# A change to a kernel

A Trainium2 kernel in Tile. Each change is traced through the code before it is run; then its result is given, and at the end why.

## The inputs

From the reference program:

~~~python
D_MODEL = 1024
BATCH = 1
SEQ = 512
DEPTH = 2
MEM_LEN = 256
BLOCK_Q = 128
H_A = 8
DH_A = 64
DC_A = 128
H_IDX = 8
DH_IDX = 64
TOPK_MAX = 256
H_SB = 8
DH_SB = 64
C_CONV = 512
CONV_W = 3
W_A = H_A * DH_A
W_SB = H_SB * DH_SB
W_BRANCH = 512
N_BRANCH = 3
H_X = 4
DH_X = 128
D_FF = 2816
N_BUCKETS = 32
MAX_DISTANCE = 128
DN_ALPHA = (2 * DEPTH) ** 0.25
DN_BETA = (8 * DEPTH) ** -0.25
LN_EPS = 1e-5
N_LN = 4
SPLITS = (W_A, DC_A, H_IDX * DH_IDX, DH_IDX, H_IDX, W_SB, W_SB, W_SB,
          C_CONV, C_CONV, C_CONV, D_MODEL, D_MODEL, D_MODEL)
P_TOTAL = sum(SPLITS)
kernel_name = "hybrid_dsa_stickbreak_shortconv_gated"
_drawn_inputs = setup_inputs
def setup_inputs(seed: int = 0) -> dict:
    key = jax.random.key(seed)
    ks = jax.random.split(key, 20)
    n = jax.random.normal
    f32 = jnp.float32
    return {
        "x": n(ks[0], (BATCH, SEQ, D_MODEL), f32),
        "mem": n(ks[1], (BATCH, MEM_LEN, D_MODEL), f32),
        "ln_g": 1.0 + 0.01 * n(ks[2], (DEPTH, N_LN, D_MODEL), f32),
        "ln_b": 0.01 * n(ks[3], (DEPTH, N_LN, D_MODEL), f32),
        "ffn_w_in": n(ks[4], (DEPTH, 2, D_MODEL, 2 * D_FF), f32) * D_MODEL ** -0.5,
        "ffn_w_out": n(ks[5], (DEPTH, 2, D_FF, D_MODEL), f32) * (D_FF ** -0.5 * DN_BETA),
        "w_mix_in": n(ks[6], (DEPTH, D_MODEL, P_TOTAL), f32) * D_MODEL ** -0.5,
        "b_gate": 0.01 * n(ks[7], (DEPTH, N_BRANCH, D_MODEL), f32),
        "kv_norm_g": 1.0 + 0.01 * n(ks[8], (DEPTH, DC_A), f32),
        "w_uk": n(ks[9], (DEPTH, H_A, DH_A, DC_A), f32) * DH_A ** -0.5,
        "w_uv": n(ks[10], (DEPTH, H_A, DC_A, DH_A), f32) * DC_A ** -0.5,
        "conv_w": n(ks[11], (DEPTH, CONV_W, C_CONV), f32) * CONV_W ** -0.5,
        "w_branch": n(ks[12], (DEPTH, N_BRANCH, W_BRANCH, D_MODEL), f32) * W_BRANCH ** -0.5,
        "w_mix_out": n(ks[13], (DEPTH, D_MODEL, D_MODEL), f32) * (D_MODEL ** -0.5 * DN_BETA),
        "xa_wq": n(ks[14], (DEPTH, D_MODEL, H_X * DH_X), f32) * D_MODEL ** -0.5,
        "xa_wkv": n(ks[15], (DEPTH, D_MODEL, 2 * H_X * DH_X), f32) * D_MODEL ** -0.5,
        "xa_wo": n(ks[16], (DEPTH, H_X * DH_X, D_MODEL), f32) * ((H_X * DH_X) ** -0.5 * DN_BETA),
        "rel_bias": 0.1 * n(ks[17], (N_BUCKETS, H_A), f32),
    }
def setup_inputs(seed=0):
    import zlib
    import numpy as np
    out = dict(_drawn_inputs(seed))
    spreads = {}
    factors = {'b_gate': 8.0, 'kv_norm_g': 8.0, 'rel_bias': 8.0}
    for name, (base, spread) in spreads.items():
        noise = np.random.default_rng([zlib.crc32(name.encode()), seed]).standard_normal(out[name].shape)
        drawn = base * np.exp(spread * noise) if base else spread * noise
        out[name] = __import__('jax').numpy.asarray(drawn.astype(out[name].dtype))
    for name, factor in factors.items():
        out[name] = (out[name] * factor).astype(out[name].dtype)
    return out
~~~

## The kernel

This version passes the check below.

~~~python
import math
from contextlib import ExitStack
import concourse.bass as bass
import concourse.tile as tile
from concourse import mybir
from concourse._compat import with_exitstack
F32 = mybir.dt.float32
F32R = mybir.dt.float32r
AF = mybir.ActivationFunctionType
OP = mybir.AluOpType
AX = mybir.AxisListType
DEPTH, S, D, M = 2, 512, 1024, 256
DFF = 2816
NJ = DFF // 128
NT = S // 128
KD = D // 128
H = 8
HX = 4
EPS = 1e-5
ALPHA = (2 * DEPTH) ** 0.25
IDX_SCALE = (8 ** -0.5) * (64 ** -0.5)
TOPK = 128
FAR = 1e30
LOW = 1e38
TAKEN = -3e38
CUT = -2e38
SKEW = 384
@with_exitstack
def trunk_kernel(ctx: ExitStack, tc: tile.TileContext, x_in, xt_in, mem_in, ln_g, ln_b, ffn_in, ffn_out,
                 mix_in, b_gate, kv_g, w_u, conv_w, branch, mix_out, xa_q, xa_k, xa_v, xa_o,
                 rel_bias, onehot, out):
    nc = tc.nc
    V, A, G, PE = nc.vector, nc.scalar, nc.gpsimd, nc.tensor
    consts = ctx.enter_context(tc.tile_pool(name="consts", bufs=1))
    big = ctx.enter_context(tc.tile_pool(name="big", bufs=1))
    wp = ctx.enter_context(tc.tile_pool(name="wp", bufs=1))
    ar = ctx.enter_context(tc.tile_pool(name="ar", bufs=1))
    small = ctx.enter_context(tc.tile_pool(name="small", bufs=8))
    psum = ctx.enter_context(tc.tile_pool(name="psum", bufs=1, space=bass.MemoryType.PSUM))
    dram = ctx.enter_context(tc.tile_pool(name="dram", bufs=1, space=bass.MemoryType.DRAM))
    NBUF = {"A": 28, "B": 14, "C": 8, "D": 4, "T": 4, "G": 3}
    NBANK = {"Z": 2, "O": 2, "X": 2, "P": 2}
    def sb(tag, dt=F32, shape=(128, 512)):
        return ar.tile(list(shape), dt, name=f"a{tag}", tag=tag, bufs=NBUF[tag])
    def pair(tag, shape=(128, 512)):
        return sb(tag, F32R, shape), sb(tag, F32R, shape)
    def bank(tag, shape=(128, 512)):
        return psum.tile(list(shape), F32, name=f"p{tag}", tag=tag, bufs=NBANK[tag])
    def sm(n=1, tag="s1"):
        return small.tile([128, n], F32, name=tag, tag=tag, bufs=8 if tag in ("mx", "sums", "m8") else 4)
    def f(ap):
        return ap.bitcast(F32)
    def mm3(o, lhs, rhs, start, stop, late_rhs=False):
        lh, ll = lhs
        rh, rl = rhs
        PE.matmul(o, lh, rh, start=start, stop=False)
        if late_rhs:
            PE.matmul(o, ll, rh, start=False, stop=False)
            PE.matmul(o, lh, rl, start=False, stop=stop)
        else:
            PE.matmul(o, lh, rl, start=False, stop=False)
            PE.matmul(o, ll, rh, start=False, stop=stop)
    def split(dst, src):
        h, l = dst
        A.copy(h, src)
        V.tensor_sub(l, src, f(h))
    def cut(hl, *idx):
        return tuple(t[idx] for t in hl)
    def load_unit(src):
        st = wp.tile([128, 1024], F32, name="wst", tag="wst", bufs=2)
        nc.sync.dma_start(st, src)
        return st
    def unit_pieces(src, n):
        st = wp.tile([128, 1024], F32, name="wst", tag="wst", bufs=2)
        hl = [wp.tile([128, 1024], F32R, name=t, tag=t, bufs=4) for t in ("wh", "wl")]
        for i in range(n):
            c = (slice(None), slice(i * 1024 // n, (i + 1) * 1024 // n))
            nc.sync.dma_start(st[c], src[c])
            split(cut(hl, *c), st[c])
            yield hl
    def unit(src, ahead=3000):
        with tc.high_priority(offset=ahead):
            st = load_unit(src)
            h = wp.tile([128, 1024], F32R, name="wh", tag="wh", bufs=4)
            l = wp.tile([128, 1024], F32R, name="wl", tag="wl", bufs=4)
            A.copy(h, st)
            V.tensor_sub(l, st, f(h))
        return h, l
    ident = consts.tile([128, 128], F32, name="ident")
    G.memset(ident, 0.0)
    G.affine_select(out=ident, in_=ident, pattern=[[-1, 128]], compare_op=OP.not_equal, fill=1.0,
                    base=0, channel_multiplier=1)
    lowmask = consts.tile([128, 128], F32, name="lowmask")
    G.memset(lowmask, 0.0)
    G.affine_select(out=lowmask, in_=lowmask, pattern=[[-1, 128]], compare_op=OP.is_ge, fill=LOW,
                    base=0, channel_multiplier=1)
    neghalf = consts.tile([128, 4], F32, name="neghalf")
    G.memset(neghalf, -0.5)
    bg = consts.tile([128, DEPTH, 3, KD], F32, name="bg")
    nc.gpsimd.dma_start(bg, b_gate)
    G.tensor_scalar(bg, bg, 0.5, None, op0=OP.mult)
    cw = consts.tile([128, DEPTH, 3, 4], F32, name="cw")
    nc.gpsimd.dma_start(cw, conv_w)
    kvg = consts.tile([128, DEPTH, 128], F32, name="kvg")
    nc.gpsimd.dma_start(kvg, bass.AP(tensor=kv_g.tensor, offset=kv_g.offset,
                                     ap=[[0, 128], [128, DEPTH], [1, 128]]))
    X = {}
    def load_x():
        for tb in range(NT):
            for hf in range(2):
                X[tb, hf] = sb("A")
                nc.scalar.dma_start(X[tb, hf], x_in[tb * 128:(tb + 1) * 128, hf * 512:(hf + 1) * 512])
    xT = {}
    def new_xT():
        xT["h"] = big.tile([128, KD, S], F32R, name="xTh", tag="xTh")
        xT["l"] = big.tile([128, KD, S], F32R, name="xTl", tag="xTl")
    def build_xT(tb, tag="X"):
        for c2 in range(2):
            p = bank(tag, (128, 4, 128))
            for i in range(4):
                PE.transpose(p[:, i, :], X[tb, c2][:, i * 128:(i + 1) * 128], ident)
            s = (slice(None), slice(4 * c2, 4 * c2 + 4), slice(tb * 128, (tb + 1) * 128))
            split((xT["h"][s], xT["l"][s]), p)
    def proj(ps, w, t0=0, n=S):
        for k in range(KD):
            mm3(ps[:, t0:t0 + n], cut(w, slice(None), slice(k * 128, (k + 1) * 128)),
                (xT["h"][:, k, t0:t0 + n], xT["l"][:, k, t0:t0 + n]), k == 0, k == KD - 1)
    def proj_first(blocks):
        for t0 in (0, 256):
            for ps, w in blocks:
                proj(ps, w, t0, 256)
    vdr = dram.tile([H, 128, SKEW], F32, name="vdr")
    vrow = dram.tile([H, SKEW], F32, name="vrow")
    def bias_rows():
        oh = sb("T")[:32, :SKEW]
        nc.gpsimd.dma_start(oh, onehot)
        ohr = sb("T", F32R)[:32, :SKEW]
        V.tensor_copy(ohr, oh)
        rb = sb("T")[:32, :128]
        G.memset(rb, 0.0)
        nc.gpsimd.dma_start(rb[:, :H], rel_bias)
        rbs = cut(pair("G"), slice(0, 32), slice(0, 128))
        split(rbs, rb)
        p = bank("X")
        for i in range(2):
            PE.matmul(p[:, :SKEW], rbs[i], ohr, start=i == 0, stop=i == 1)
        t = sb("T")
        A.copy(t[:H, :SKEW], p[:H, :SKEW])
        far = sm(1, "far")
        V.tensor_copy(far[:H], t[:H, 0:1])
        V.tensor_scalar(t[:H, :SKEW], t[:H, :SKEW], far[:H], -1.0, op0=OP.subtract, op1=OP.mult)
        nc.gpsimd.dma_start(vrow, t[:H, :SKEW])
        nc.gpsimd.dma_start(vdr, vrow[:, None, :].to_broadcast([H, 128, SKEW]))
    def ln_load(l, i):
        gb = []
        for src in (ln_g, ln_b):
            for hf in range(2):
                t = sb("T")
                nc.scalar.dma_start(t, bass.AP(tensor=src.tensor, offset=src.offset + (l * 4 + i) * D + hf * 512,
                                               ap=[[0, 128], [1, 512]]))
                gb.append(t)
        return gb
    def resid(tb, hf, ps, coef, st):
        V.scalar_tensor_tensor(X[tb, hf], ps, coef, X[tb, hf], op0=OP.mult, op1=OP.add)
        V.bn_stats(st[:, hf, :], X[tb, hf])
    def layer_norm(tb, st, gb, final, tag="X"):
        mv = sm(2, "mv")
        V.bn_aggr(mv, st)
        rs = sm(1, "rs")
        G.tensor_scalar(rs, mv[:, 1:2], EPS / (ALPHA * ALPHA), None, op0=OP.add)
        G.tensor_tensor(rs, rs, neghalf[:, :1], op=OP.pow)
        for hf in range(2):
            c = slice(hf * 512, (hf + 1) * 512)
            V.scalar_tensor_tensor(X[tb, hf], X[tb, hf], mv[:, 0:1], gb[hf], op0=OP.subtract, op1=OP.mult)
            V.scalar_tensor_tensor(X[tb, hf], X[tb, hf], rs, gb[2 + hf], op0=OP.mult, op1=OP.add)
            if final:
                nc.scalar.dma_start(out[tb * 128:(tb + 1) * 128, c], X[tb, hf])
        if not final:
            build_xT(tb, tag)
    def out_blocks(lhs, src, coef, l, i):
        nu = len(lhs) // 2
        gb = ln_load(l, i)
        new_xT()
        ws = [[unit(src(hf, u)) for u in range(nu)] for hf in range(2)]
        for tb in range(NT):
            st = small.tile([128, 2, 6], F32, name="st", tag="st", bufs=6)
            for hf in range(2):
                acc = bank("PZOX"[tb])
                for j in range(2 * nu):
                    mm3(acc, cut(lhs[j], slice(None), slice(tb * 128, (tb + 1) * 128)),
                        cut(ws[hf][j // 2], slice(None), slice(j % 2 * 512, (j % 2 + 1) * 512)),
                        j == 0, j == 2 * nu - 1)
                resid(tb, hf, acc, coef, st)
            layer_norm(tb, st, gb, False, "XPOX"[tb])
    def out_product(lhs, src, coef, l, i, hold, final=False):
        n = len(lhs)
        nu = n // 2
        sts = [small.tile([128, 2, 6], F32, name="st", tag="st", bufs=6) for _ in range(NT)]
        def step(acc, tb, u, w):
            for i2 in range(2):
                j = 2 * u + i2
                mm3(acc, cut(lhs[j], slice(None), slice(tb * 128, (tb + 1) * 128)),
                    cut(w, slice(None), slice(i2 * 512, (i2 + 1) * 512)), j == 0, j == n - 1)
        for hf in range(2):
            if hf == 1:
                gb = ln_load(l, i)
            accs = [bank("ZZOO"[tb]) for tb in range(NT)]
            held = []
            for u in range(nu):
                w = unit(src(hf, u))
                if hf == 1 and u >= nu - hold:
                    held.append((u, w))
                    continue
                for tb in range(NT):
                    step(accs[tb], tb, u, w)
            if hf == 1 and not final:
                new_xT()
            for tb in range(NT):
                for u, w in held:
                    step(accs[tb], tb, u, w)
                resid(tb, hf, accs[tb], coef, sts[tb])
                if hf == 1:
                    layer_norm(tb, sts[tb], gb, final, "PXXX"[tb])
    def glu(j, pa, pb, gT):
        t = sb("G")
        A.activation(t, pa, AF.Silu)
        V.tensor_mul(t, pb, t)
        tag = "A" if j < 10 else "B" if j < 17 else "C" if j < 21 else "D"
        gT.append(pair(tag))
        split(gT[j], t)
    def ffn(l, k, final=False, pre=None):
        gT = []
        first = []
        for j in range(2):
            for ab in range(2):
                first.append((bank("PZ"[j]), pre.pop(0) if pre else unit(ffn_in[l, k, j, ab])))
        proj_first(first)
        for j in range(2):
            glu(j, first[2 * j][0], first[2 * j + 1][0], gT)
        for j in range(2, NJ):
            ps = []
            for ab in range(2):
                w = unit(ffn_in[l, k, j, ab])
                ps.append(bank("P"))
                proj(ps[-1], w)
            glu(j, ps[0], ps[1], gT)
            if l == 0 and k == 0 and j == 5:
                load_x()
            if l == 0 and k == 0 and j == 4:
                bias_rows()
        out_product(gT, lambda hf, u: ffn_out[l, k, hf, u], 0.5 / ALPHA, l, 3 * k, 4, final)
    xsp = dram.tile([NT, 2, 128, 512], F32, name="xsp")
    def pack_q(tag, ps, t0=0):
        out = []
        for hp in range(2):
            t = sb(tag, F32R)
            r, o = slice(hp * 64, hp * 64 + 64), slice(64 - hp * 64, 128 - hp * 64)
            A.copy(t[r, t0:], ps[r, t0:])
            V.tensor_sub(t[o, t0:], ps[r, t0:], f(t[r, t0:]))
            out.append(t)
        return out
    def low_rows(tag, src, high, hp):
        t = sb(tag, F32R)
        r, o = slice(hp * 64, hp * 64 + 64), slice(64 - hp * 64, 128 - hp * 64)
        G.memset(f(t[o, :]), 0.0)
        V.tensor_sub(t[r, :], src[r, :], f(high[r, :]))
        return t
    def dot64(o, q, kd, kl, c0, W):
        PE.matmul(o, q[:, c0:c0 + 128], kd[:, :W], start=True, stop=False)
        PE.matmul(o, q[:, c0:c0 + 128], kl[:, :W], start=False, stop=True)
    def transposed(P, kb):
        n = (4 - kb) * 128
        pt = bank("X")
        for qb in range(kb, 4):
            PE.transpose(pt[:, (qb - kb) * 128:(qb - kb + 1) * 128], P[qb][:, kb * 128:(kb + 1) * 128], ident)
        pT = pair("D")
        split(cut(pT, slice(None), slice(0, n)), pt[:, :n])
        return cut(pT, slice(None), slice(0, n))
    def mixer(l):
        for tb in range(NT):
            for hf in range(2):
                nc.scalar.dma_start(xsp[tb, hf], X[tb, hf])
                del X[tb, hf]
        def block(i, t0=0):
            w = unit(mix_in[l, i])
            ps = bank("P")
            proj(ps, w, t0, S - t0)
            return ps
        first = [(bank(t), unit(mix_in[l, i])) for t, i in (("P", 0), ("P", 1), ("Z", 6), ("Z", 7))]
        proj_first(first)
        yc, ya, yb, acc = [], [], [], {}
        def conv_in(pcc, pch):
            c = sb("G")
            A.copy(c, pcc)
            z = small.tile([128, S + 4], F32, name="zc", tag="zc", bufs=1)
            G.memset(z[:, :2], 0.0)
            V.tensor_mul(z[:, 2:S + 2], pch, c)
            return z
        def conv(j):
            z = z0 if j == 0 else conv_in(block(6 + 3 * j), block(7 + 3 * j))
            y = sb("G")
            A.activation(y, z[:, 2:S + 2], AF.Copy, scale=cw[:, l, 2, j:j + 1])
            V.scalar_tensor_tensor(y, z[:, 1:S + 1], cw[:, l, 1, j:j + 1], y, op0=OP.mult, op1=OP.add)
            V.scalar_tensor_tensor(y, z[:, 0:S], cw[:, l, 0, j:j + 1], y, op0=OP.mult, op1=OP.add)
            pcb = block(8 + 3 * j)
            V.tensor_mul(y, pcb, y)
            yc.append(pair("A"))
            split(yc[j], y)
        z0 = conv_in(first[2][0], first[3][0])
        raw = sb("T")
        A.copy(raw, first[0][0])
        pt = bank("X", (128, 4, 128))
        for b in range(4):
            PE.transpose(pt[:, b, :], raw[:, b * 128:(b + 1) * 128], ident)
        cn = sb("T", shape=(128, 4, 128))
        ss = sm(4, "ss")
        for b in range(4):
            A.activation(cn[:, b, :], pt[:, b, :], AF.Square, accum_out=ss[:, b:b + 1])
        rk = sm(4, "rk")
        G.tensor_scalar(rk, ss, 1.0 / 128, EPS, op0=OP.mult, op1=OP.add)
        G.tensor_tensor(rk, rk, neghalf, op=OP.pow)
        for b in range(4):
            V.scalar_tensor_tensor(cn[:, b, :], pt[:, b, :], rk[:, b:b + 1], kvg[:, l, :], op0=OP.mult,
                                   op1=OP.mult)
        ck = pair("A", (128, 4, 128))
        split(ck, cn)
        pt = bank("X")
        for b in range(4):
            PE.transpose(pt[:, b * 128:(b + 1) * 128], cn[:, b, :], ident)
        ckT = pair("A")
        split(ckT, pt)
        pik = first[1][0]
        raw = sb("T")
        A.copy(raw, pik)
        ikd, ikl = pair("D")
        for o in (0, 64):
            s = (slice(o, o + 64), slice(None))
            A.copy(ikd[s], pik[0:64, :])
            V.tensor_sub(ikl[s], pik[0:64, :], f(ikd[s]))
        pt = bank("X", (128, 4, 128))
        for b in range(4):
            PE.transpose(pt[:, b, :], raw[:, b * 128:(b + 1) * 128], ident)
        iw = small.tile([128, 4, 8], F32, name="iw", tag="iw", bufs=2)
        A.activation(iw, pt[:, :, 64:72], AF.Copy, scale=IDX_SCALE)
        scores = big.tile([128, 1152], F32, name="scores", tag="scores")
        sc = {1: scores[:, 0:256], 2: scores[:, 256:640], 3: scores[:, 640:1152]}
        for p in range(4):
            iq = pack_q("B", block(2 + p, 128), 128)
            for hp in range(2):
                h = 2 * p + hp
                for qb in (1, 2, 3):
                    W = (qb + 1) * 128
                    z = bank("Z")
                    dot64(z[:, :W], iq[hp], ikd, ikl, qb * 128, W)
                    r = sb("T")
                    A.activation(r[:, :W], z[:, :W], AF.Relu)
                    wcol = iw[:, qb, h:h + 1]
                    if h == 0:
                        V.tensor_scalar(sc[qb][:, :W], r[:, :W], wcol, None, op0=OP.mult)
                    else:
                        V.scalar_tensor_tensor(sc[qb][:, :W], r[:, :W], wcol, sc[qb][:, :W],
                                               op0=OP.mult, op1=OP.add)
        for qb in (1, 2, 3):
            d = slice(qb * 128, (qb + 1) * 128)
            V.tensor_sub(sc[qb][:, d], sc[qb][:, d], lowmask)
        def topk_rounds(r0, r1):
            for r in range(r0, r1):
                for qb in (1, 2, 3):
                    W = (qb + 1) * 128
                    m8 = sm(8, "m8")
                    V.max(m8, sc[qb][:, :W])
                    V.match_replace(out=sc[qb][:, :W], in_to_replace=m8, in_values=sc[qb][:, :W],
                                    imm_value=TAKEN)
                    if r == TOPK // 8 - 1:
                        V.tensor_scalar(sc[qb][:, :W], sc[qb][:, :W], CUT, FAR, op0=OP.is_gt, op1=OP.mult)
        def sb_proj(p):
            q = pack_q("B", block(18 + 3 * p))
            pk = block(19 + 3 * p)
            kd = [sb("B", F32R) for _ in range(2)]
            kl = []
            for hp in range(2):
                r = slice(hp * 64, hp * 64 + 64)
                for o in (hp, 1 - hp):
                    A.copy(kd[hp][o * 64:o * 64 + 64, :], pk[r, :])
                kl.append(low_rows("B", pk, kd[hp], hp))
            pv = block(20 + 3 * p)
            vr = sb("G")
            A.copy(vr, pv)
            pt = bank("X", (128, 4, 128))
            for b in range(4):
                PE.transpose(pt[:, b, :], vr[:, b * 128:(b + 1) * 128], ident)
            vt = []
            for hp in range(2):
                t = sb("B", F32R, (128, 4, 128))
                r, o = slice(hp * 64, hp * 64 + 64), slice(64 - hp * 64, 128 - hp * 64)
                A.copy(t[:, :, r], pt[:, :, r])
                V.tensor_sub(t[:, :, o], pt[:, :, r], f(t[:, :, r]))
                vt.append(t)
            yb.append(pair("A"))
            return q, kd, kl, vt
        def sb_weights(pr, hp):
            q, kd, kl, vt = pr
            P = []
            for qb in range(4):
                W = (qb + 1) * 128
                d = slice(qb * 128, W)
                z = bank("Z")
                dot64(z[:, :W], q[hp], kd[hp], kl[hp], qb * 128, W)
                m = sb("T")
                A.activation(m[:, :W], z[:, :W], AF.Sigmoid, scale=-0.125)
                s = sb("C")
                A.activation(s[:, :W], z[:, :W], AF.Sigmoid, scale=0.125)
                for t, fill in ((m, 1.0), (s, 0.0)):
                    G.affine_select(out=t[:, d], in_=t[:, d], pattern=[[-1, 128]], compare_op=OP.is_gt,
                                    fill=fill, base=0, channel_multiplier=1)
                mr = m[:, :W][:, ::-1]
                V.tensor_tensor_scan(mr, mr, mr, 1.0, op0=OP.mult, op1=OP.bypass)
                ins = V.tensor_mul(s[:, :W - 1], s[:, :W - 1], m[:, 1:W])
                P.append(s)
            return P, ins
        def sb_values(pr, p, hp, P):
            r, o = slice(hp * 64, hp * 64 + 64), slice(64 - hp * 64, 128 - hp * 64)
            po = bank("O")
            pT = transposed(P, 0)
            for kb in range(4):
                cur, pT = pT, transposed(P, kb + 1) if kb < 3 else None
                for i in range(2):
                    PE.matmul(po[:, kb * 128:], pr[3][hp][:, kb, :], cur[i], start=kb == 0 and i == 0,
                              stop=kb == 3 and i == 1)
            t = sb("T")
            A.copy(t[r, :], po[o, :])
            V.tensor_add(t[r, :], po[r, :], t[r, :])
            split(cut(yb[p], r, slice(None)), t[r, :])
        def open_gate(b, j, tag="G"):
            pg = block(34 + 8 * b + j)
            g = sb(tag)
            A.activation(g, pg, AF.Tanh, scale=0.5, bias=bg[:, l, b, j:j + 1])
            return g
        def gate(b, j, ys, w, i, g=None):
            g = g or open_gate(b, j)
            pb = bank("P")
            for k in range(4):
                mm3(pb, cut(w, slice(None), slice(i * 512 + k * 128, i * 512 + (k + 1) * 128)), ys[k],
                    k == 0, k == 3)
            if j in acc:
                V.scalar_tensor_tensor(g, g, 1.0, pb, op0=OP.add, op1=OP.mult)
                V.tensor_add(acc[j], acc[j], g)
            else:
                acc[j] = sb("A")
                V.scalar_tensor_tensor(acc[j], g, 1.0, pb, op0=OP.add, op1=OP.mult)
        def gates(b, jp, ys, early={}):
            w = unit(branch[l, jp, b])
            for i in range(2):
                gate(b, 2 * jp + i, ys, w, i, early.get(2 * jp + i))
        pend = None
        for st in range(8):
            p, hp = divmod(st, 2)
            if hp == 0:
                pr = sb_proj(p)
            P, ins = sb_weights(pr, hp)
            if st < 4:
                conv(st)
            else:
                gates(2, st - 4, yc)
            if pend:
                sb_values(*pend)
            pend = (pr, p, hp, P)
            with tc.issue_after(ins.ins):
                topk_rounds(2 * st, 2 * st + 2)
        sb_values(*pend)
        w_st = load_unit(w_u[l])
        ukd = [sb("B", F32R) for _ in range(2)]
        ukl = []
        wuv = pair("B")
        for hp in range(2):
            r, o = slice(hp * 64, hp * 64 + 64), slice(64 - hp * 64, 128 - hp * 64)
            for o2 in (r, o):
                A.copy(ukd[hp][o2, :], w_st[r, 0:512])
            ukl.append(low_rows("B", w_st[:, 0:512], ukd[hp], hp))
        split(wuv, w_st[:, 512:])
        def dsa_weights(qa, p, hp):
            h = 2 * p + hp
            rows = slice(hp * 64, hp * 64 + 64)
            toep = small.tile([128, 256], F32, name="toep", tag="toep", bufs=2)
            nc.scalar.dma_start(toep, bass.AP(tensor=vdr.tensor, offset=vdr.offset + h * 128 * SKEW + 128,
                                              ap=[[SKEW - 1, 128], [1, 256]]))
            pq = bank("Z")
            c = slice(p * 128, (p + 1) * 128)
            PE.matmul(pq, ukd[hp][:, c], qa[hp], start=True, stop=False)
            PE.matmul(pq, ukl[hp][:, c], qa[hp], start=False, stop=True)
            ql = pair("B")
            A.activation(ql[0], pq, AF.Copy, scale=-0.125)
            V.scalar_tensor_tensor(ql[1], pq, -0.125, f(ql[0]), op0=OP.mult, op1=OP.subtract)
            P = []
            for qb in range(4):
                W = (qb + 1) * 128
                z = bank("Z")
                mm3(z[:, :W], cut(ql, slice(None), slice(qb * 128, W)), cut(ckT, slice(None), slice(0, W)),
                    True, True)
                n0 = max(W - 256, 0)
                V.tensor_add(z[:, n0:W], z[:, n0:W], toep[:, 256 - (W - n0):])
                e = sb("C")
                mx = sm(1, "mx")
                V.tensor_tensor_reduce(out=e[:, :W], in0=z[:, :W], in1=sc[qb][:, :W] if qb else lowmask,
                                       scale=1.0, scalar=3e38, op0=OP.add, op1=OP.min, accum_out=mx)
                sums = sm(1, "sums")
                A.activation(e[:, :W], e[:, :W], AF.Exp, scale=-1.0, bias=mx, accum_out=sums)
                V.reciprocal(sums, sums)
                V.tensor_scalar(e[:, :W], e[:, :W], sums, None, op0=OP.mult)
                P.append(e)
            return P
        def dsa_values(p, hp, P):
            rows = slice(hp * 64, hp * 64 + 64)
            o = bank("O")
            pT = transposed(P, 0)
            for kb in range(4):
                cur, pT = pT, transposed(P, kb + 1) if kb < 3 else None
                mm3(o[:, kb * 128:], cut(ck, slice(None), kb, slice(None)), cur, kb == 0, kb == 3, True)
            oT = pair("D")
            split(oT, o)
            py = bank("O")
            mm3(py, cut(wuv, slice(None), slice(p * 128, (p + 1) * 128)), oT, True, True, True)
            split(cut(ya[p], rows, slice(None)), py[rows, :])
        pend = None
        for st in range(8):
            p, hp = divmod(st, 2)
            if hp == 0:
                qa = pack_q("B", block(30 + p))
                ya.append(pair("A"))
            P = dsa_weights(qa, p, hp)
            if hp == 0:
                gw = unit(branch[l, p, 1])
            gate(1, st, yb, gw, hp)
            if pend:
                dsa_values(*pend)
            pend = (p, hp, P)
        early = {j: open_gate(0, j, "T") for j in range(4)}
        mT = memory_load()
        dsa_values(*pend)
        kT = memory_keys(l, mT)
        mg = []
        for jp in range(4):
            gates(0, jp, ya, early)
            for j in (2 * jp, 2 * jp + 1):
                mg.append(pair("B" if j < 7 else "C"))
                split(mg[j], acc[j])
        for tb in range(NT):
            for hf in range(2):
                X[tb, hf] = sb("A")
                nc.scalar.dma_start(X[tb, hf], xsp[tb, hf])
        out_product(mg, lambda hf, u: mix_out[l, hf, u], 0.5 / ALPHA, l, 1, 4)
        return kT, mT
    def memory_load():
        mT = [pair("A", (128, 2, M)) for _ in range(4)]
        for i in range(4):
            t = sb("C", shape=(128, 2, M))
            nc.scalar.dma_start(t, mem_in[i])
            split(mT[i], t)
        return mT
    def memory_keys(l, mT):
        kT = [pair("A", (128, 2, M)) for _ in range(2)]
        for h in range(HX):
            w = unit(xa_k[l, h])
            ps = bank("Z")
            for k in range(KD):
                mm3(ps[:, :M], cut(w, slice(None), slice(k * 128, (k + 1) * 128)),
                    cut(mT[k // 2], slice(None), k % 2, slice(None)), k == 0, k == KD - 1)
            split(cut(kT[h // 2], slice(None), h % 2, slice(None)), ps[:, :M])
        return kT
    def memory_values(l, mT, between):
        vs = [pair("A") for _ in range(2)]
        ps = [bank("P") for _ in range(2)]
        ws = [unit(xa_v[l, u]) for u in range(4)]
        for mb in range(2):
            for k in range(KD):
                mm3(ps[mb], cut(mT[k // 2], slice(None), k % 2, slice(mb * 128, (mb + 1) * 128)),
                    cut(ws[k // 2], slice(None), slice(k % 2 * 512, (k % 2 + 1) * 512)), k == 0, k == KD - 1)
            split(vs[mb], ps[mb])
            between(mb)
        return vs
    def cross(l, kT, mT):
        scale = 128 ** -0.5
        first = [(bank("P" if h < 2 else "Z"), unit(xa_q[l, h])) for h in range(HX)]
        q = [pair("B") for _ in range(HX)]
        oT = []
        def queries(t):
            c = (slice(None), slice(t * 256, t * 256 + 256))
            for h in range(HX):
                proj(*first[h], t * 256, 256)
            for h in range(HX):
                split(cut(q[h], *c), first[h][0][c])
        def weights(t, h):
            e = sb("C", shape=(128, 2, M))
            z = bank("O", (128, 2, M))
            for i in range(2):
                qb = 2 * t + i
                mm3(z[:, i, :], cut(q[h], slice(None), slice(qb * 128, (qb + 1) * 128)),
                    cut(kT[h // 2], slice(None), h % 2, slice(None)), True, True)
            mx = sm(2, "mx")
            V.tensor_reduce(mx, z, axis=AX.X, op=OP.max)
            V.tensor_scalar(mx, mx, -scale, None, op0=OP.mult)
            sums = sm(2, "sums")
            for i in range(2):
                A.activation(e[:, i, :], z[:, i, :], AF.Exp, scale=scale, bias=mx[:, i:i + 1],
                             accum_out=sums[:, i:i + 1])
            V.reciprocal(sums, sums)
            for i in range(2):
                V.tensor_scalar(e[:, i, :], e[:, i, :], sums[:, i:i + 1], None, op0=OP.mult)
            return e
        def turned(e):
            pt = bank("X", (128, 2, 256))
            for mb in range(2):
                for i in range(2):
                    PE.transpose(pt[:, mb, i * 128:(i + 1) * 128], e[:, i, mb * 128:(mb + 1) * 128], ident)
            pT = pair("D", (128, 2, 256))
            split(pT, pt)
            return pT
        def values(t, h, pT):
            o = bank("O")
            for mb in range(2):
                mm3(o[:, :256], cut(vs[mb], slice(None), slice(h * 128, (h + 1) * 128)),
                    cut(pT, slice(None), mb, slice(None)), mb == 0, mb == 1, True)
            split(cut(oT[h], slice(None), slice(t * 256, t * 256 + 256)), o[:, :256])
        queries(0)
        e = {(0, h): weights(0, h) for h in range(HX)}
        queries(1)
        e.update({(1, h): weights(1, h) for h in range(HX)})
        order = [(t, h) for t in range(2) for h in range(HX)]
        pT = {}
        def turn(n):
            if n < len(order):
                pT[n] = turned(e[order[n]])
        vs = memory_values(l, mT, lambda mb: turn(mb))
        oT += [pair("A") for _ in range(HX)]
        for n, (t, h) in enumerate(order):
            values(t, h, pT[n])
            turn(n + 2)
        out_blocks(oT, lambda hf, u: xa_o[l, hf, u], 1.0 / ALPHA, l, 2)
    new_xT()
    with tc.high_priority(offset=8000):
        head = unit_pieces(ffn_in[0, 0, 0, 0], 2)
        for n in range(8):
            if n in (0, 2):
                w0 = next(head)
            t = sb("C", shape=(128, 2, 256))
            nc.sync.dma_start(t, xt_in[n // 4, n % 4])
            s = (slice(None), slice(2 * (n % 4), 2 * (n % 4) + 2), slice(n // 4 * 256, n // 4 * 256 + 256))
            split((xT["h"][s], xT["l"][s]), t)
            if n == 3:
                w1 = unit(ffn_in[0, 0, 0, 1], 0)
    pre = [w0, w1]
    for l in range(DEPTH):
        ffn(l, 0, pre=pre)
        cross(l, *mixer(l))
        ffn(l, 1, final=l == DEPTH - 1)
def _layout(inp):
    import numpy as np
    a = {k: np.asarray(v) for k, v in inp.items()}
    L = DEPTH
    c = np.ascontiguousarray
    def cols(w):
        n = w.shape[-1] // 128
        return w.reshape(L, KD, 128, n, 128).transpose(0, 3, 2, 1, 4).reshape(L, n, 128, 1024)
    def rows(w):
        n = w.shape[1] // 256
        return w.reshape(L, n, 2, 128, 2, 512).transpose(0, 4, 1, 3, 2, 5).reshape(L, 2, n, 128, 1024)
    w = a["ffn_w_in"].reshape(L, 2, KD, 128, 2, NJ, 128)
    ffn_in = w.transpose(0, 1, 5, 4, 3, 2, 6).reshape(L, 2, NJ, 2, 128, 1024)
    ffn_out = a["ffn_w_out"].reshape(L, 2, NJ // 2, 2, 128, 2, 512).transpose(0, 1, 5, 2, 4, 3, 6)
    ffn_out = ffn_out.reshape(L, 2, 2, NJ // 2, 128, 1024)
    o = np.cumsum([0, 512, 128, 512, 64, 8, 512, 512, 512, 512, 512, 512, 1024, 1024, 1024])
    qa, ckv, iq, ik, iw, qs, ks, vs, cb, cc, ch, ga, gb, gc = [
        a["w_mix_in"][:, :, o[i]:o[i + 1]] for i in range(14)]
    def b(t, j):
        return t[:, :, j * 128:(j + 1) * 128]
    pad = np.zeros((L, D, 56), np.float32)
    parts = [ckv, ik, iw, pad, iq]
    parts += [b(t, j) for j in range(4) for t in (cc, ch, cb)]
    parts += [b(t, j) for j in range(4) for t in (qs, ks, vs)]
    parts += [qa, ga, gb, gc]
    mix_in = cols(np.concatenate(parts, axis=-1))
    br = a["w_branch"].reshape(L, 3, 4, 128, 4, 2, 128).transpose(0, 4, 1, 3, 5, 2, 6)
    br = br.reshape(L, 4, 3, 128, 1024)
    wuk = a["w_uk"].reshape(L, 4, 128, 128).transpose(0, 2, 1, 3).reshape(L, 128, 512)
    wuv = a["w_uv"].transpose(0, 2, 1, 3).reshape(L, 128, 512)
    xk, xv = a["xa_wkv"][:, :, :512], a["xa_wkv"][:, :, 512:]
    xv = xv.reshape(L, 4, 2, 128, 512).transpose(0, 1, 3, 2, 4).reshape(L, 4, 128, 1024)
    idx = 256 - np.arange(SKEW)
    n = np.maximum(idx, 0)
    nf = np.maximum(n, 1).astype(np.float32)
    large = 16 + (np.log(nf / np.float32(16)) / np.float32(math.log(8.0)) * np.float32(16)).astype(np.int32)
    bucket = np.where(n < 16, n, np.minimum(large, 31))
    onehot = ((np.arange(32)[:, None] == bucket[None, :]) & (idx >= 0)[None, :]).astype(np.float32)
    return {k: c(v) for k, v in {
        "x": a["x"].reshape(S, D), "xt": a["x"].reshape(2, 256, 4, 2, 128).transpose(0, 2, 4, 3, 1),
        "mem": a["mem"].reshape(M, 4, 2, 128).transpose(1, 3, 2, 0), "ln_g": a["ln_g"], "ln_b": a["ln_b"],
        "ffn_in": ffn_in, "ffn_out": ffn_out, "mix_in": mix_in,
        "b_gate": a["b_gate"].reshape(L, 3, KD, 128).transpose(3, 0, 1, 2),
        "kv_g": a["kv_norm_g"], "w_u": np.concatenate([wuk, wuv], axis=-1),
        "conv_w": a["conv_w"].reshape(L, 3, 4, 128).transpose(3, 0, 1, 2),
        "branch": br, "mix_out": rows(a["w_mix_out"]), "xa_q": cols(a["xa_wq"]), "xa_k": cols(xk),
        "xa_v": xv, "xa_o": rows(a["xa_wo"]), "rel_bias": a["rel_bias"], "onehot": onehot}.items()}
def kernel(**inputs):
    import concourse.bacc as _bacc
    import concourse.tile as _tile
    from concourse import mybir as _mybir
    from concourse.bass_utils import run_bass_kernel_spmd as _run
    nc = _bacc.Bacc("TRN2", target_bir_lowering=False, num_devices=1)
    arrays, args = {}, []
    for name, v in _layout(inputs).items():
        arrays[f"in_{name}"] = v
        args.append(nc.dram_tensor(f"in_{name}", v.shape, _mybir.dt.from_np(v.dtype), kind="ExternalInput").ap())
    args.append(nc.dram_tensor("out_x", (S, D), F32, kind="ExternalOutput").ap())
    with _tile.TileContext(nc, schedule_with_timeline_sim=True) as tc:
        trunk_kernel(tc, *args)
    r = _run(nc, [arrays], core_ids=[0])
    return r.results[0]["out_x"].reshape(1, S, D)
~~~

## The check

Each version is built for the chip and then run in the instruction-level simulator with its race detector on. The run must end, and the outputs must be finite and agree with the reference within bounds. A version can fail by a data race, a semaphore race, a deadlock, NaN or inf, wrong values, a read of memory that it has not written, or a refusal by the build. The simulator fills memory that was never written with NaN and refuses most reads of bytes that still belong to an earlier tile. Tile gives a tile its slot at its first write; tiles of one tag take their slots in the order in which the code first writes them, while other ready work may be reordered; a deadlock over slots is found when the kernel is built.

## Change 1, to the kernel above

~~~diff
--- before.py
+++ after.py
@@ -250,15 +250,55 @@
                 bias_rows()
         out_product(gT, lambda hf, u: ffn_out[l, k, hf, u], 0.5 / ALPHA, l, 3 * k, 4, final)
     xsp = dram.tile([NT, 2, 128, 512], F32, name="xsp")
-    def pack_q(tag, ps, t0=0):
+    def pack_q(tag, ps, t0=0, scale=None):
         out = []
         for hp in range(2):
             t = sb(tag, F32R)
             r, o = slice(hp * 64, hp * 64 + 64), slice(64 - hp * 64, 128 - hp * 64)
-            A.copy(t[r, t0:], ps[r, t0:])
-            V.tensor_sub(t[o, t0:], ps[r, t0:], f(t[r, t0:]))
+            if scale is None:
+                A.copy(t[r, t0:], ps[r, t0:])
+                V.tensor_sub(t[o, t0:], ps[r, t0:], f(t[r, t0:]))
+            else:
+                A.activation(t[r, t0:], ps[r, t0:], AF.Copy, scale=scale)
+                V.scalar_tensor_tensor(t[o, t0:], ps[r, t0:], scale, f(t[r, t0:]), op0=OP.mult, op1=OP.subtract)
             out.append(t)
         return out
+    def pack_k(pk):
+        kd = [sb("B", F32R) for _ in range(2)]
+        kl = []
+        for hp in range(2):
+            r = slice(hp * 64, hp * 64 + 64)
+            for o in (hp, 1 - hp):
+                A.copy(kd[hp][o * 64:o * 64 + 64, :], pk[r, :])
+            kl.append(low_rows("B", pk, kd[hp], hp))
+        return kd, kl
+    def pack_v(pv):
+        vr = sb("G")
+        A.copy(vr, pv)
+        pt = bank("X", (128, 4, 128))
+        for b in range(4):
+            PE.transpose(pt[:, b, :], vr[:, b * 128:(b + 1) * 128], ident)
+        vt = []
+        for hp in range(2):
+            t = sb("B", F32R, (128, 4, 128))
+            r, o = slice(hp * 64, hp * 64 + 64), slice(64 - hp * 64, 128 - hp * 64)
+            A.copy(t[:, :, r], pt[:, :, r])
+            V.tensor_sub(t[:, :, o], pt[:, :, r], f(t[:, :, r]))
+            vt.append(t)
+        return vt
+    def head_values(vt, y, hp, P):
+        r, o = slice(hp * 64, hp * 64 + 64), slice(64 - hp * 64, 128 - hp * 64)
+        po = bank("O")
+        pT = transposed(P, 0)
+        for kb in range(4):
+            cur, pT = pT, transposed(P, kb + 1) if kb < 3 else None
+            for i in range(2):
+                PE.matmul(po[:, kb * 128:], vt[hp][:, kb, :], cur[i], start=kb == 0 and i == 0,
+                          stop=kb == 3 and i == 1)
+        t = sb("T")
+        A.copy(t[r, :], po[o, :])
+        V.tensor_add(t[r, :], po[r, :], t[r, :])
+        split(cut(y, r, slice(None)), t[r, :])
     def low_rows(tag, src, high, hp):
         t = sb(tag, F32R)
         r, o = slice(hp * 64, hp * 64 + 64), slice(64 - hp * 64, 128 - hp * 64)
@@ -322,8 +362,6 @@
         for b in range(4):
             V.scalar_tensor_tensor(cn[:, b, :], pt[:, b, :], rk[:, b:b + 1], kvg[:, l, :], op0=OP.mult,
                                    op1=OP.mult)
-        ck = pair("A", (128, 4, 128))
-        split(ck, cn)
         pt = bank("X")
         for b in range(4):
             PE.transpose(pt[:, b * 128:(b + 1) * 128], cn[:, b, :], ident)
@@ -375,27 +413,8 @@
                         V.tensor_scalar(sc[qb][:, :W], sc[qb][:, :W], CUT, FAR, op0=OP.is_gt, op1=OP.mult)
         def sb_proj(p):
             q = pack_q("B", block(18 + 3 * p))
-            pk = block(19 + 3 * p)
-            kd = [sb("B", F32R) for _ in range(2)]
-            kl = []
-            for hp in range(2):
-                r = slice(hp * 64, hp * 64 + 64)
-                for o in (hp, 1 - hp):
-                    A.copy(kd[hp][o * 64:o * 64 + 64, :], pk[r, :])
-                kl.append(low_rows("B", pk, kd[hp], hp))
-            pv = block(20 + 3 * p)
-            vr = sb("G")
-            A.copy(vr, pv)
-            pt = bank("X", (128, 4, 128))
-            for b in range(4):
-                PE.transpose(pt[:, b, :], vr[:, b * 128:(b + 1) * 128], ident)
-            vt = []
-            for hp in range(2):
-                t = sb("B", F32R, (128, 4, 128))
-                r, o = slice(hp * 64, hp * 64 + 64), slice(64 - hp * 64, 128 - hp * 64)
-                A.copy(t[:, :, r], pt[:, :, r])
-                V.tensor_sub(t[:, :, o], pt[:, :, r], f(t[:, :, r]))
-                vt.append(t)
+            kd, kl = pack_k(block(19 + 3 * p))
+            vt = pack_v(block(20 + 3 * p))
             yb.append(pair("A"))
             return q, kd, kl, vt
         def sb_weights(pr, hp):
@@ -418,19 +437,6 @@
                 ins = V.tensor_mul(s[:, :W - 1], s[:, :W - 1], m[:, 1:W])
                 P.append(s)
             return P, ins
-        def sb_values(pr, p, hp, P):
-            r, o = slice(hp * 64, hp * 64 + 64), slice(64 - hp * 64, 128 - hp * 64)
-            po = bank("O")
-            pT = transposed(P, 0)
-            for kb in range(4):
-                cur, pT = pT, transposed(P, kb + 1) if kb < 3 else None
-                for i in range(2):
-                    PE.matmul(po[:, kb * 128:], pr[3][hp][:, kb, :], cur[i], start=kb == 0 and i == 0,
-                              stop=kb == 3 and i == 1)
-            t = sb("T")
-            A.copy(t[r, :], po[o, :])
-            V.tensor_add(t[r, :], po[r, :], t[r, :])
-            split(cut(yb[p], r, slice(None)), t[r, :])
         def open_gate(b, j, tag="G"):
             pg = block(34 + 8 * b + j)
             g = sb(tag)
@@ -463,40 +469,37 @@
             else:
                 gates(2, st - 4, yc)
             if pend:
-                sb_values(*pend)
-            pend = (pr, p, hp, P)
+                head_values(*pend)
+            pend = (pr[3], yb[p], hp, P)
             with tc.issue_after(ins.ins):
                 topk_rounds(2 * st, 2 * st + 2)
-        sb_values(*pend)
+        head_values(*pend)
         w_st = load_unit(w_u[l])
-        ukd = [sb("B", F32R) for _ in range(2)]
-        ukl = []
-        wuv = pair("B")
-        for hp in range(2):
-            r, o = slice(hp * 64, hp * 64 + 64), slice(64 - hp * 64, 128 - hp * 64)
-            for o2 in (r, o):
-                A.copy(ukd[hp][o2, :], w_st[r, 0:512])
-            ukl.append(low_rows("B", w_st[:, 0:512], ukd[hp], hp))
+        pt = bank("X")
+        for p in range(4):
+            PE.transpose(pt[:, p * 128:(p + 1) * 128], w_st[:, p * 128:(p + 1) * 128], ident)
+        wuk, wuv = pair("B"), pair("A")
+        split(wuk, pt)
         split(wuv, w_st[:, 512:])
-        def dsa_weights(qa, p, hp):
+        def expand(w, p):
+            ps = bank("Z")
+            mm3(ps, cut(w, slice(None), slice(p * 128, (p + 1) * 128)), ckT, True, True)
+            return ps
+        def dsa_proj(p):
+            q = pack_q("B", block(30 + p), 0, -0.125)
+            kd, kl = pack_k(expand(wuk, p))
+            return q, kd, kl, pack_v(expand(wuv, p))
+        def dsa_weights(pr, p, hp):
             h = 2 * p + hp
-            rows = slice(hp * 64, hp * 64 + 64)
+            q, kd, kl, vt = pr
             toep = small.tile([128, 256], F32, name="toep", tag="toep", bufs=2)
             nc.scalar.dma_start(toep, bass.AP(tensor=vdr.tensor, offset=vdr.offset + h * 128 * SKEW + 128,
                                               ap=[[SKEW - 1, 128], [1, 256]]))
-            pq = bank("Z")
-            c = slice(p * 128, (p + 1) * 128)
-            PE.matmul(pq, ukd[hp][:, c], qa[hp], start=True, stop=False)
-            PE.matmul(pq, ukl[hp][:, c], qa[hp], start=False, stop=True)
-            ql = pair("B")
-            A.activation(ql[0], pq, AF.Copy, scale=-0.125)
-            V.scalar_tensor_tensor(ql[1], pq, -0.125, f(ql[0]), op0=OP.mult, op1=OP.subtract)
             P = []
             for qb in range(4):
                 W = (qb + 1) * 128
                 z = bank("Z")
-                mm3(z[:, :W], cut(ql, slice(None), slice(qb * 128, W)), cut(ckT, slice(None), slice(0, W)),
-                    True, True)
+                dot64(z[:, :W], q[hp], kd[hp], kl[hp], qb * 128, W)
                 n0 = max(W - 256, 0)
                 V.tensor_add(z[:, n0:W], z[:, n0:W], toep[:, 256 - (W - n0):])
                 e = sb("C")
@@ -509,34 +512,22 @@
                 V.tensor_scalar(e[:, :W], e[:, :W], sums, None, op0=OP.mult)
                 P.append(e)
             return P
-        def dsa_values(p, hp, P):
-            rows = slice(hp * 64, hp * 64 + 64)
-            o = bank("O")
-            pT = transposed(P, 0)
-            for kb in range(4):
-                cur, pT = pT, transposed(P, kb + 1) if kb < 3 else None
-                mm3(o[:, kb * 128:], cut(ck, slice(None), kb, slice(None)), cur, kb == 0, kb == 3, True)
-            oT = pair("D")
-            split(oT, o)
-            py = bank("O")
-            mm3(py, cut(wuv, slice(None), slice(p * 128, (p + 1) * 128)), oT, True, True, True)
-            split(cut(ya[p], rows, slice(None)), py[rows, :])
         pend = None
         for st in range(8):
             p, hp = divmod(st, 2)
             if hp == 0:
-                qa = pack_q("B", block(30 + p))
+                pr = dsa_proj(p)
                 ya.append(pair("A"))
-            P = dsa_weights(qa, p, hp)
+            P = dsa_weights(pr, p, hp)
             if hp == 0:
                 gw = unit(branch[l, p, 1])
             gate(1, st, yb, gw, hp)
             if pend:
-                dsa_values(*pend)
-            pend = (p, hp, P)
+                head_values(*pend)
+            pend = (pr[3], ya[p], hp, P)
         early = {j: open_gate(0, j, "T") for j in range(4)}
         mT = memory_load()
-        dsa_values(*pend)
+        head_values(*pend)
         kT = memory_keys(l, mT)
         mg = []
         for jp in range(4):
~~~

### Trace

1. The diff, in order.
- `pack_q` gains `scale`. With a scale it uses `A.activation(... AF.Copy, scale=scale)` and `V.scalar_tensor_tensor`.
- `pack_k` is lifted out of `sb_proj` (tag B: `kd` 2, `kl` 2).
- `pack_v` is lifted out (tag G 1, bank X 1, tag B 2).
- `head_values` is lifted out of `sb_values` (bank O, X and D through `transposed`, one `sb("T")`).
- `ck` (two A tiles) is removed. `ckT` stays.
- `ukd`, `ukl` and the B-tagged `wuv` become `wuk` (B pair, from four transposes into bank X) and `wuv` (A pair).
- `expand` is new (bank Z). `dsa_proj` is new (8 B tiles per p).
- `dsa_weights` drops `pq` and `ql` and calls `dot64`.
- `dsa_values` (banks O, D pair `oT`, no T tile) is removed. `head_values` takes its place, inside the loop and once after `early`.

2. Scaled `pack_q`: is the operand legal and the sum right? `t[r]` receives the rounded -0.125·q. The vector op computes `ps[r]*scale - f(t[r])` into rows `o`. It has one PSUM input and one SBUF input, and both start at partition hp*64. Both are written before `dot64` reads all 128 rows, and t0 = 0 covers all 512 columns.

3. Layout of `wuk`. In `_layout`, `wuk` has partition (head in pair, dh) and free (pair, dc). The transpose of `w_st[:, p*128:(p+1)*128]` gives [dc, hp*64+dh] at the same columns. `expand(wuk, p)` contracts dc with `ckT` [dc, token] and yields keys [hp*64+dh, 512]. `wuv` is already [dc, h*64+dh], so `expand(wuv, p)` yields values with heads on partitions. `pack_v` turns them to [token, block, hp*64+dh], as the stick-breaking branch does. `split(wuk, pt)` and `split(wuv, w_st[:, 512:])` write every byte before those reads.

4. `dot64`. `q[hp]` holds high on rows r and low on rows o. `kd` holds high keys on both halves, and `kl` holds low keys on r and zeros on o. The sum is qh·kh + ql·kh + qh·kl, equal to -0.125·q·k as before. The sign expected by `op1=OP.min` and `scale=-1.0` is kept.

5. Tag B, 14 slots. At p=0: `wuk` 2 + q, kd, kl, vt 8 = 10. At p=1 (st=2), the new q and kd reach 14. The new kl needs slots, and p=0's q, kd and kl were last read in `dsa_weights` at st=1, which waits on nothing later. The need is at most wuk 2 + vt[p=0] 2 + new 8 = 12, and p=3 needs no more. Then `mg` j=0..6 takes 14 after all of these have had their last read. Tag B does not block.

6. Tag A, 28 slots. In the dsa loop: ckT 2, wuv 2, yb 8, acc 8, ya 8 = 28. At `memory_load`, yb was last read by `gate(1, 7, ...)`, which frees 8 for mT. ckT and wuv were last read at p=3's `expand`, so `kT` (4) takes their slots. The count fits, with wuv standing where ck stood.

7. PSUM. `expand(wuk, p)` takes one of two Z banks and is drained by `pack_k`. The second `expand` takes another and is drained by the copy in `pack_v`. The Z banks in `dsa_weights` follow in turn. In `head_values` one O bank is held while X banks turn over. No cycle appears here.

8. Tag T, `NBUF["T"] = 4`. `head_values` does `t = sb("T")`, which the removed `dsa_values` did not. Inside the loop, at st=1..7, other T users are short-lived: each `t` dies at its `split`, and `open_gate` uses G by default. Those trips pass.

9. After the loop the order is:
`early = {j: open_gate(0, j, "T") for j in range(4)}`
`mT = memory_load()`
`head_values(*pend)`
Each `open_gate(0, j, "T")` first writes a T tile through `A.activation(g, pg, AF.Tanh, ...)`. Four tiles, j=0..3, take four slots. When is the first released? `early` is consumed in `gates(0, jp, ya, early)`: `gate` computes `pb` over `for k in range(4)` with `ys[k]`, then `V.scalar_tensor_tensor(g, g, 1.0, pb, ...)` and `V.tensor_add(acc[j], acc[j], g)`. So g of j=0 lives until `pb` is complete, and `pb` reads `ya[3]` over all 128 partitions.

10. Who writes `ya[3]` rows 64..127? Only the last `head_values`, with pend = (pr[3], ya[3], 1, P), through `split(cut(y, r, slice(None)), t[r, :])`. Its `t` is the fifth live T tile. It needs a slot freed by early[0..3], each of which waits for `gate(0, j)`, which waits for `ya[3]`, which waits for `t`. The circle is closed.

11. Can order break it? Tiles of one tag are first written in code order, so `t` cannot take its slot before early[3]. The last T tile before `early` is that of the st=7 `head_values`; its release only lets early[3] in. No `early` tile can be dropped sooner: `early.get(2 * jp + i)` hands the same tile to `gate`, and `g = g or open_gate(b, j)` reuses it. In the old code the last `dsa_values` used O, X and D only, so the four T tiles could be parked there safely.

12. Remaining places. `memory_load` uses tag C tiles while the last P holds 4 of 8, as before. `w_st` is a wst tile read by PE and by `split`, then released. In `head_values`, cross-half reads of `po` into `t[r]` have the form used by the former `sb_values`.

13. Weighing: arithmetic, layouts and tags A and B close. The T tag has five tiles that must live together in four slots, in layer 0 already, on every schedule. The forecast is a deadlock over slots, found while the kernel is built.

Verdict before the run: it deadlocks (chance of passing: 3 in 100).

### Result

The version deadlocked.

~~~text
DeadlockException: Deadlock detected!
Tile zc_14350 (needed by I-14351, InstMemset from kernel.py::336) is waiting for a slot of tag 'zc' (without tag= or offset=, a tile's tag is its name) of pool 'small' (bufs=1); all of that tag's slots are held by zc_13655.
Tile toep_16583 (needed by I-16584, InstDMACopy from kernel.py::496) is waiting for a slot of tag 'toep' (without tag= or offset=, a tile's tag is its name) of pool 'small' (bufs=2); all of that tag's slots are held by toep_16273, toep_16373.
Tile aT_6918 (needed by I-6919, InstTensorCopy from kernel.py::299) is waiting for a slot of tag 'T' of pool 'ar' (bufs=4); all of that tag's slots are held by aT_6754, aT_6787, aT_6820, aT_6853.
Tile aA_7367 (needed by I-7368, InstDMACopy from kernel.py::541) is waiting for a slot of tag 'A' of pool 'ar' (bufs=28); all of that tag's slots are held by aA_4403, aA_4451, aA_4619, aA_4667, aA_4961, aA_5009, aA_5177, aA_5225, aA_5421, aA_5422, aA_5731, aA_5732, aA_6085, aA_6086, aA_6439, aA_6440, aA_6855, aA_6856, aA_6857, aA_6858, aA_6859, aA_6860, aA_6861, aA_6862, aA_6923, aA_6924, aA_6925, aA_6926.
Tile wst_7263 (needed by I-7264, InstDMACopy from kernel.py::71) is waiting for a slot of tag 'wst' (without tag= or offset=, a tile's tag is its name) of pool 'wp' (bufs=2); all of that tag's slots are held by wst_7201, wst_7257.
Tile wh_7203 (needed by I-7205, InstTensorCopy from kernel.py::86) is waiting for a slot of tag 'wh' (without tag= or offset=, a tile's tag is its name) of pool 'wp' (bufs=4); all of that tag's slots are held by wh_7061, wh_7105, wh_7149, wh_7155.
Tile pP_7109 (needed by I-7110, InstMatmult from kernel.py::56) is waiting for a slot of tag 'P' of pool 'psum' (bufs=2); all of that tag's slots are held by pP_7065, pP_7080.
If the tiles on a line above must be live at the same time, raise bufs= for their tag or give some of them another tag.
  line 705, in kernel: with _tile.TileContext(nc, schedule_with_timeline_sim=True) as tc:
~~~

## Trying a fix

Steps 8 to 11 found this. At kernel.py::299, I-6919 needs aT_6918, the last `head_values` `t`; aT_6754, aT_6787, aT_6820 and aT_6853 are `early`. The repair must put that one `t` outside T; tag G holds only short-lived tiles, and `early` stays parked.

~~~diff
--- before.py
+++ after.py
@@ -287,5 +287,5 @@
             vt.append(t)
         return vt
-    def head_values(vt, y, hp, P):
+    def head_values(vt, y, hp, P, tag="T"):
         r, o = slice(hp * 64, hp * 64 + 64), slice(64 - hp * 64, 128 - hp * 64)
         po = bank("O")
@@ -296,5 +296,5 @@
                 PE.matmul(po[:, kb * 128:], vt[hp][:, kb, :], cur[i], start=kb == 0 and i == 0,
                           stop=kb == 3 and i == 1)
-        t = sb("T")
+        t = sb(tag)
         A.copy(t[r, :], po[o, :])
         V.tensor_add(t[r, :], po[r, :], t[r, :])
@@ -528,5 +528,5 @@
         early = {j: open_gate(0, j, "T") for j in range(4)}
         mT = memory_load()
-        head_values(*pend)
+        head_values(*pend, "G")
         kT = memory_keys(l, mT)
         mg = []
~~~

The last `t` now needs a G slot. Earlier G tiles, `vr` and the gate of `gate(1, 7, ...)`, die without `ya[3]`, and later ones follow in code order, so no circle remains. No memory is added. Tag A is exactly full at 28 when `kT` takes the slots of `ckT` and `wuv`, yet those are read out by then. The residual risk is a numerical or slot fault in the rewritten branch that the deadlock hid. Chance of passing: 87 in 100.

The patched version passed the check.

The run confirms that this build finds no slot deadlock and that the outputs pass in the simulator; the patched version was not run on a chip. The patch cures the fault: the last `t` no longer competes with the parked `early` tiles, which stay where they were, and the change is kept whole. The repair did not have to put `t` outside T: calling the last `head_values` before the line that fills `early` would also let `t` take and release its slot before the four tiles are parked. It gives up a little freedom in tag G, where the gates for j = 4 to 7 first write after `t`.

## Why change 1 failed

The rule that decides the case is that a tile may wait for a slot only if some holder of that tag can be released without it. It comes from the check's statement on first writes in code order, together with `NBUF["T"] = 4`. Before the change, the removed `dsa_values` protected these lines: it took no T tile, so all four slots could be parked until the gates read `ya`.

On a chip. The build stops while the instructions are being ordered, so no program exists and nothing reaches a chip.

The trace in hindsight. Steps 9 to 11 decided it, and they hold: the path from the parked tiles through `ya[3]` was found before the run. Recounts agree with steps 5 and 6: in the dsa loop tag B needs at most 2 + 2 + 8 = 12 of 14, `mg` later fills all 14, and tag A needs at most 2 + 2 + 8 + 8 + 8 = 28 of 28. At the stall tag A holds 8 `acc`, 8 `ya`, 8 `mT` and 4 `kT` tiles, again 28, as step 6 implies; the reload of `X` only waits behind the same circle. The passing run of the patched version settles the doubts over arithmetic, layout and tags A and B for the simulator.

To carry over. When a helper takes more tiles of a tag than the one it replaces, count that tag at every call site, including a call placed after other tiles of the tag are parked. Check whether the parked tiles' last readers depend on the helper's output.
